# A change to a kernel

A Trainium2 kernel in raw Bass. Each change is traced through the code before it is run; then its result is given, and at the end why.

## The inputs

From the reference program:

~~~python
D_MODEL = 1024
BATCH = 1
SEQ = 1024
DEPTH = 2
DEC_BATCH = 8
DEC_SEQ = 16
PAST_LEN = 512
CHUNK = 64
QBLOCK = 128
EPS = 1e-6
NEG = -1e30
CONV_W = 256
CONV_K = 3
MLA_HEADS = 4
Q_LORA = 256
KV_LORA = 128
QK_NOPE = 128
QK_ROPE = 64
V_HEAD = 128
MLA_W = MLA_HEADS * V_HEAD
MLA_THETA = 10000.0
MLA_SCALE = (QK_NOPE + QK_ROPE) ** -0.5
SWA_HEADS = 4
SWA_KV_HEADS = 2
SWA_G = SWA_HEADS // SWA_KV_HEADS
SWA_HD = 64
SWA_W = SWA_HEADS * SWA_HD
WINDOW = 128
SWA_CACHE = WINDOW - CHUNK
SWA_THETA = 150000.0
D_MIX = CONV_W + MLA_W + SWA_W
IN_SIZES = (CONV_W, CONV_W, CONV_W, CONV_W,
            Q_LORA, KV_LORA, QK_ROPE, MLA_W,
            SWA_HEADS * SWA_HD, SWA_KV_HEADS * SWA_HD, SWA_KV_HEADS * SWA_HD, SWA_W)
D_IN = sum(IN_SIZES)
kernel_name = "hybrid_stream_conv_mla_swasink_step"
_drawn_inputs = setup_inputs
def setup_inputs(seed: int = 0) -> dict:
    key = jax.random.key(seed)
    ks = jax.random.split(key, 21)
    def nrm(k, shape, scale):
        return jax.random.normal(k, shape, jnp.float32) * scale
    return {
        "x_prompt": nrm(ks[0], (BATCH, SEQ, D_MODEL), 1.0),
        "x_sample": nrm(ks[1], (DEC_BATCH, DEC_SEQ, D_MODEL), 1.0),
        "c_prompt": nrm(ks[2], (BATCH, D_MODEL), 1.0),
        "c_sample": nrm(ks[3], (DEC_BATCH, D_MODEL), 1.0),
        "cache_conv": nrm(ks[4], (DEPTH, DEC_BATCH, CONV_K - 1, CONV_W), 1.0),
        "cache_mla_ckv": nrm(ks[5], (DEPTH, DEC_BATCH, PAST_LEN, KV_LORA), 1.0),
        "cache_mla_krope": nrm(ks[6], (DEPTH, DEC_BATCH, PAST_LEN, QK_ROPE), 1.0),
        "cache_swa_k": nrm(ks[7], (DEPTH, DEC_BATCH, SWA_CACHE, SWA_KV_HEADS, SWA_HD), 1.0),
        "cache_swa_v": nrm(ks[8], (DEPTH, DEC_BATCH, SWA_CACHE, SWA_KV_HEADS, SWA_HD), 1.0),
        "norm_g": 1.0 + nrm(ks[9], (DEPTH, D_MODEL), 0.05),
        "w_mod": nrm(ks[10], (DEPTH, D_MODEL, 3 * D_MODEL), D_MODEL ** -0.5),
        "b_mod": nrm(ks[11], (DEPTH, 3 * D_MODEL), 0.01),
        "w_in": nrm(ks[12], (DEPTH, D_MODEL, D_IN), D_MODEL ** -0.5),
        "conv_w": nrm(ks[13], (DEPTH, CONV_K, CONV_W), CONV_K ** -0.5),
        "q_norm_g": 1.0 + nrm(ks[14], (DEPTH, Q_LORA), 0.05),
        "kv_norm_g": 1.0 + nrm(ks[15], (DEPTH, KV_LORA), 0.05),
        "w_uq": nrm(ks[16], (DEPTH, Q_LORA, MLA_HEADS * (QK_NOPE + QK_ROPE)), Q_LORA ** -0.5),
        "w_ukv": nrm(ks[17], (DEPTH, KV_LORA, MLA_HEADS * (QK_NOPE + V_HEAD)), KV_LORA ** -0.5),
        "swa_sink": nrm(ks[18], (DEPTH, SWA_HEADS), 1.0),
        "w_out": nrm(ks[19], (DEPTH, D_MIX, D_MODEL), D_MIX ** -0.5),
        "final_norm_g": 1.0 + nrm(ks[20], (D_MODEL,), 0.05),
    }
def setup_inputs(seed=0):
    import zlib
    import numpy as np
    out = dict(_drawn_inputs(seed))
    spreads = {}
    factors = {'cache_mla_krope': 3.418, 'q_norm_g': 8.0, 'swa_sink': 8.0}
    for name, (base, spread) in spreads.items():
        noise = np.random.default_rng([zlib.crc32(name.encode()), seed]).standard_normal(out[name].shape)
        drawn = base * np.exp(spread * noise) if base else spread * noise
        out[name] = __import__('jax').numpy.asarray(drawn.astype(out[name].dtype))
    for name, factor in factors.items():
        out[name] = (out[name] * factor).astype(out[name].dtype)
    return out
~~~

## The kernel

This version passes the check below. Parts that the changes do not touch are left out, as marked.

~~~python
import numpy as np
import concourse.bass as bass
from concourse import mybir
F32 = mybir.dt.float32
F32R = mybir.dt.float32r
BF16 = mybir.dt.bfloat16
ACT = mybir.ActivationFunctionType
ALU = mybir.AluOpType
AX = mybir.AxisListType
P = 128
D = 1024
KD = D // P
DEPTH = 2
SEQ, NB, TS = 1024, 8, 16
NTOK = SEQ + NB * TS
TILES = NTOK // P
ST = TILES - 1
PAST = 512
BLK = 384
NBLK = NTOK // BLK
# ... lines 21 to 23 left out
HEADS = 4
# ... lines 25 to 31 left out
NIN, NOUT = 2 * len(PAIRS), KD
# ... lines 33 to 40 left out
def plan_loads(last):
# ... lines 42 to 53 left out
    for x, slot in zip(loads, slots):
        landed[slot] += 16 * {"out": 3, "again": 3}.get(x[0], 2 if x in (("in", CV_H), ("next", 0)) else 1)
        plan[x] = (slot, landed[slot])
    plan[("in", 0)], plan[("in", 1)] = (0, 0), (1, 0)
    return loads, plan, landed
# ... lines 59 to 67 stand in the diff
        nonlocal job, unit
        units = len(keys)
        groups.append(dict(kind=kind, idx=idx, jobs=list(range(job, job + jobs)), keys=keys,
# ... lines 71 to 80 stand in the diff
UNIT_OF = {n: g for g in GROUPS for n in g["units"]}
# ... lines 82 to 97 stand in the diff
    SLOT_FREE[_j] = GROUP_OF[_same[-1]]["units"][-1] if _same else None
def plan_steps():
    steps, done, row = [], {"exp": -1, "norm": -1, "turn": -1, "scores": -1}, None
    def put(what, i):
        steps.append((what, i))
        if what in done:
            done[what] = i
    def exps(upto):
        while done["exp"] < min(upto, done["scores"]):
            j = done["exp"] + 1
            if SLOT_FREE[j] is not None and SLOT_FREE[j] > done["turn"]:
                return
            put("exp", j)
    def norms(upto):
# ... lines 112 to 178 stand in the diff
DVE_STEPS, ACT_STEPS = 196, 50
class Signal:
    def __init__(self, nc, name, per, first=0):
        self.sem, self.per, self.name, self.first = nc.alloc_semaphore(name), per, name, first
    def at(self, layer, k):
        return layer * self.per + k + self.first
class Lane:
    def __init__(self, eng, layer, own=None):
        self.eng, self.layer, self.own, self.count = eng, layer, own, {}
    def link(self, ins, sig=None):
        sig = sig or self.own
        ins.then_inc(sig.sem, 1)
        begun = sig.per - sig.first if self.layer == -1 else 0
        self.count[sig.name] = self.count.get(sig.name, begun) + 1
        self.eng.wait_ge(sig.sem, sig.at(self.layer, self.count[sig.name]))
def build(nc, io):
    H_AT, X_AT, G_AT, RAW_AT, SPL_AT, TAB_AT, ZT_AT, SM_AT = (
        0, 73728, 115200, 152064, 168448, 184832, 194048, 203424)
    base = -(-nc.sbuf_base // 32) * 32
    def at(name, off, shape, dt=F32):
        return nc.alloc_sbuf_tensor_at(name, shape, dt, offset=base + off)
# ... lines 200 to 204 left out
    cq = at("cq", X_AT, [P, 2, NTOK])
    ckvT = at("ckvT", X_AT + 9216, [P, NTOK])
    ckv = at("ckv", X_AT + 13824, [P, TILES, P])
    krT = at("krT", X_AT + 18432, [P, NTOK])
# ... lines 209 to 215 stand in the diff
    w_hi = [at(f"w_hi{s}", SPL_AT + 8192 * s, [P, KD, P], F32R) for s in range(2)]
    w_lo = [at(f"w_lo{s}", SPL_AT + 8192 * s + 4096, [P, KD, P], F32R) for s in range(2)]
    for s in range(4):
# ... lines 219 to 227 left out
    w_uv = at("w_uv", ZT_AT + 4608, [P, HEADS, P])
# ... lines 229 to 235 left out
    qas = at("qas", ZT_AT + 2048, [P, NB, 64])
# ... lines 237 to 241 left out
    probs_lo = at("probs_lo", H_AT, [P, 6, 1024])
    probs_hi = at("probs_hi", X_AT + 23040, [P, 2, 1024])
    qa = at("qa", H_AT + 24576, [P, HEADS, NTOK])
    qr = at("qr", H_AT + 43008, [P, 2, NTOK])
# ... lines 246 to 254 stand in the diff
    sv_half = [at("sv_half0", X_AT + 13824, [P, 4, P]), at("sv_half1", X_AT + 15872, [P, 3, P])]
    probs_p = [at(f"probs_p{i}", TAB_AT + 2048 * i, [P, HEADS, P]) for i in range(2)]
    pT_p = [at(f"pT_p{i}", TAB_AT + 4096 + 2048 * i, [P, 2, 2 * P]) for i in range(2)]
    small = [SM_AT]
# ... lines 259 to 268 left out
    mod = sm("mod", [P, 3, KD, 1 + NB])
# ... lines 270 to 282 left out
    qrs = sm("qrs", [P, PAIRS_S, 64])
# ... lines 284 to 299 left out
    psum = nc.alloc_psum_tensor("psum", [P, 8, 512], F32)
# ... lines 301 to 310 left out
    mlc_in = [sg(f"mla_cache_landed{b}", 16 * 3) for b in range(PAIRS_S)]
# ... lines 312 to 354 left out
    q_lo = sg("queries_lo_ready", ST - SPLIT_FROM)
# ... lines 356 to 359 left out
    qa_c = sg("q_latent_copied_by_scalar", HEADS * NBLK // 2)
    qa_v = sg("q_latent_copied_by_vector", HEADS * NBLK // 2)
    qas_ok = sg("q_latent_sample_ready", 2)
    qrs_ok = sg("q_rope_sample_ready", 1)
    score = sg("scores_ready", NJOBS)
    negmax = sg("negmax_ready", NJOBS)
    expd = sg("exp_ready", NJOBS)
    p_ok = sg("probs_ready", NJOBS)
    pt_T = sg("probs_turned", NUNITS)
    pt_c = [sg("probs_turned_copied_by_scalar", COPIER.count(0)), sg("probs_turned_copied_by_vector", COPIER.count(1))]
    pv = sg("values_weighted", NUNITS)
# ... lines 371 to 379 left out
    ol_c = sg("latent_out_copied", len(GROUPS))
    conv_ok = sg("convolution_gated", 1)
    uv_mm = sg("mla_out_summed", TILES)
    uv_ok = sg("mla_gated", TILES)
# ... lines 384 to 415 left out
    def tile(t):
        return slice(t * P, (t + 1) * P)
# ... lines 418 to 421 left out
    HALVES = (slice(0, 64), slice(64, 128))
# ... lines 423 to 440 left out
            return s, src, lambda w: w[:, :, :].rearrange("p k (a d) -> p k a d", a=2)
        return s, r[:, :, (c % 2) * P:(c % 2 + 1) * P], lambda w: w[:, :, :]
    def job_width(j):
# ... lines 444 to 453 stand in the diff
    local_t = psum[:, 6:8, 2 * P:4 * P]
    local_v = psum[:, 6, 2 * P:4 * P]
    with nc.Block() as block:
        @block.sync
        def _(sp):
            sp.dma_start(ident[:], io["c_ident"]).then_inc(s_const.sem, 16)
            sp.dma_start(masks_f[:], io["c_masks"]).then_inc(s_const.sem, 16)
            sp.dma_start(crow[0:1, :], io["c_prompt"]).then_inc(s_c.sem, 16)
            sp.dma_start(crow[1:1 + NB, :], io["c_sample"]).then_inc(s_c.sem, 16)
# ... lines 463 to 465 left out
            sp.dma_start(tok[:, ST, :], io["x_sample"].rearrange("b t d -> (b t) d")).then_inc(s_tok[2].sem, 16)
            def load_pair(layer, i, slot):
                c0, w = PAIRS[i]
                src = io["w_in"][layer].rearrange("(k p) n -> p k n", p=P)[:, :, c0:c0 + w]
                for ks in ((slice(4, 8), slice(0, 4)) if i == CV_H else (slice(0, KD),)):
                    sp.dma_start(raw[:, slot, ks, 0:w], src[:, ks]).then_inc(w_in[slot].sem, 16)
            def load_vectors(layer):
                sp.dma_start(vectors[:], io["vectors"][layer]).then_inc(vec_in.sem, 16)
            load_vectors(0)
            for half in range(2):
                src = io["w_mod"][0].rearrange("(k p) n -> p k n", p=P)
                for i in range(2):
                    for a in range(2):
                        at_ = D * a + 512 * half
# ... lines 480 to 482 left out
            sp.dma_start(tab[:], io["c_rope"][0]).then_inc(tab_in.sem, 16)
# ... lines 484 to 487 left out
            def layer(L, last):
                lane = Lane(sp, L)
                loads, plan, _ = plans[last]
                def free(x):
                    kind, i = x
                    if kind in ("in", "out", "again"):
                        sp.wait_ge(lo_w.sem, lo_w.at(lane.layer, 2 * i + {"in": 0, "out": NIN, "again": NIN + NOUT}[kind]))
                    elif kind == "uq":
                        sp.wait_ge(qr_mm.sem, qr_mm.at(lane.layer, 2 * NBLK))
# ... lines 497 to 502 left out
                def load(x):
                    kind, i = x
                    slot = plan[x][0]
                    before = [y for y in [("in", 0), ("in", 1)] + loads[:loads.index(x)] if plan[y][0] == slot][-1]
                    free(before)
                    sem = w_in[slot].sem
                    if kind in ("gate", "next"):
                        lm, col = (L, 2 * D + 256 * i) if kind == "gate" else (L + 1, 256 * i)
                        src = io["w_mod"][lm].rearrange("(k p) n -> p k n", p=P)[:, :, col:col + 256]
                        for ks in ((slice(4, 8), slice(0, 4)) if col == 0 else (slice(0, KD),)):
                            sp.dma_start(raw[:, slot, ks], src[:, ks]).then_inc(sem, 16)
# ... lines 514 to 517 left out
                    elif kind == "ukv":
                        sp.dma_start(w_qkT[:], io["w_qkT"][L]).then_inc(sem, 16)
                    elif kind == "uq":
                        sp.dma_start(w_uqr[:], io["w_uqr"][L]).then_inc(sem, 16)
                    else:
                        cols = slice(256 * i, 256 * i + 256)
                        src = io["w_out"][L, 0:768].rearrange("(k p) n -> p k n", p=P)[:, :, cols]
                        for kv in range(2):
                            src2 = io["w_out"][L, 768 + 128 * kv:896 + 128 * kv].rearrange(
                                "(g p) n -> p g n", g=2)[:, :, cols]
                            sp.dma_start(raw[HALVES[kv], slot, 6:8, :], src2).then_inc(sem, 16)
                        sp.dma_start(raw[:, slot, 0:6, :], src).then_inc(sem, 16)
                def rope_table(which, used):
# ... lines 531 to 545 stand in the diff
                        rope_table(1, 1)
                    elif x_ == ("in", CV_H):
                        sp.wait_ge(svt_c.sem, svt_c.at(lane.layer, 3))
                        for i, w in enumerate((4, 3)):
# ... lines 550 to 553 left out
                for i in range(2):
                    sp.dma_start(sv_s[i][0:CH], io["cache_swa_v"][L, i]).then_inc(sws_in.sem, 16)
                    for j in range(4):
                        b = 4 * i + j
                        sp.dma_start(sv_s[i][CH:OWN_KEYS, j, :], sv[TS * b:TS * b + TS, ST, :]).then_inc(sws_in.sem, 16)
                sp.wait_ge(score_p.sem, score_p.at(lane.layer, 6))
                sp.dma_start(sk_s[:], io["cache_swa_kT"][L]).then_inc(sws_in.sem, 16)
                load(("uq", 0))
                load(("ukv", 0))
                sp.wait_ge(lat_ok.sem, lat_ok.at(lane.layer, 2 * NBLK))
                sp.dma_start(io["mla_ckvT"][L], ckvT[:]).then_inc(outs.sem, 16)
                sp.dma_start(io["mla_kropeT"][L], krT[0:64, :]).then_inc(outs.sem, 16)
                sp.dma_start(io["swa_kT"][L], skT[:, SEQ - CH:NTOK]).then_inc(outs.sem, 16)
                sp.dma_start(io["swa_v"][L], sv[:, ST - 1:TILES, :]).then_inc(outs.sem, 16)
                sp.wait_ge(z_dve.sem, z_dve.at(lane.layer, 2 * CV_B + 1))
                sp.dma_start(io["conv_stateT"][L], state[:]).then_inc(outs.sem, 16)
                sp.wait_ge(pv_p.sem, pv_p.at(lane.layer, TILES))
                rope_table(0, 4)
                sp.wait_ge(conv_ok.sem, conv_ok.at(lane.layer, 1))
# ... lines 573 to 579 stand in the diff
                    todo.append((when[before], load, x_))
                for _, do, what in sorted(todo, key=lambda e: e[0]):
                    do(what)
# ... lines 583 to 589 left out
                if last:
                    sp.dma_start(fing[:], io["final_norm_g"].unsqueeze(0).broadcast_to([P, D])).then_inc(s_fing.sem, 16)
# ... lines 592 to 595 left out
                sp.dma_start(tab[:], io["c_rope"][0]).then_inc(tab_in.sem, 16)
# ... lines 597 to 620 left out
        def _(pool):
# ... lines 622 to 662 left out
        def _(pe):
# ... lines 664 to 748 left out
            def layer(L, last):
                lane = Lane(pe, L)
                plan = plans[last][1]
                def modulation(kind, i, sig):
                    s, count = plan[(kind, i)]
                    pe.wait_ge(w_in[s].sem, w_in[s].at(lane.layer, count))
# ... lines 755 to 766 left out
                def chunk(c, s):
                    pe.wait_ge(lo_w.sem, lo_w.at(lane.layer, c - 1))
                    pe.wait_ge(z_dve.sem, z_dve.at(lane.layer, c - 1))
                    products(s, [(n, 3 * s + n) for n in range(NBLK)], range(KD)).then_inc(z_done.sem, 1)
# ... lines 771 to 790 left out
                def first_out():
                    pe.wait_ge(lo_w.sem, lo_w.at(lane.layer, NIN))
                    pe.wait_ge(z_dve.sem, z_dve.at(lane.layer, NIN))
                    for n in range(2):
                        for half in range(2):
                            pe.wait_ge(lo_h.sem, lo_h.at(lane.layer, 2 + 2 * n + half + 1))
                            for s in range(2):
# ... lines 798 to 803 stand in the diff
                    s = k % 2
                    products(w_slot(NIN + k), [(n, 3 * s + n) for n in range(2)], range(KD)).then_inc(z_done.sem, 1)
                def out_b(j, spread=False):
                    k = ORDER_B[j]
                    c = NIN + k + (NOUT if j >= 6 else 0)
                    if j == 0:
                        pe.wait_ge(lo_h.sem, lo_h.at(lane.layer, 2 + 2 * NBLK))
# ... lines 811 to 853 left out
                def local_scores(t):
# ... lines 855 to 868 left out
                    for i in range(2 if t < ST else 0):
                        for a in range(2):
# ... lines 871 to 873 left out
                            for kv, half in enumerate(HALVES):
                                to = local_s[HALVES[a], kv, P * i:P * i + P]
# ... lines 876 to 890 left out
                def local_weigh(t):
# ... lines 892 to 894 left out
                    for b in range(NB if t == ST else 0):
                        i, j = divmod(b, 4)
                        for kv, half in enumerate(HALVES):
                            to = local_v[half, :].rearrange("p (g t) -> p g t", g=2)[:, :, TS * b:TS * b + TS]
# ... lines 899 to 917 left out
                def query_weights(k):
                    if k == 0:
                        s, count = plan[("ukv", 0)]
# ... lines 921 to 946 left out
                s_uq, count = plan[("uq", 0)]
                pe.wait_ge(w_in[s_uq].sem, w_in[s_uq].at(lane.layer, count))
# ... lines 949 to 977 left out
                def all_latent_queries():
                    for copied in (qa_c, qa_v):
                        pe.wait_ge(copied.sem, copied.at(lane.layer, HEADS * NBLK // 2))
                bank7 = [qa_v, HEADS * NBLK // 2]
                def free_bank7():
                    pe.wait_ge(bank7[0].sem, bank7[0].at(lane.layer, bank7[1]))
# ... lines 984 to 994 stand in the diff
                            half = HALVES[i % 2]
                            all_latent_queries()
                            pe.matmul(out[:, 0:w], qa[:, i, tile(t)], ckvT[:, 0:w], start=True, stop=False)
                            pe.matmul(out[:, 0:w], qr[half, i // 2, tile(t)], krT[half, 0:w], start=False, stop=False)
                        elif i == 0:
                            pe.wait_ge(key_lo.sem, key_lo.at(lane.layer, 2))
                            pe.wait_ge(q_st.sem, q_st.at(lane.layer, t - SPLIT_FROM + 1))
                        for a in range(0, w if t >= SPLIT_FROM else 0, 512):
                            b = min(a + 512, w)
                            for n, (q, k) in enumerate(((qa_hi[t % 2][:, i, :], ckv_hi), (qa_hi[t % 2][:, i, :], ckv_lo),
                                                        (qa_lo[t % 2][:, i, :], ckv_hi),
                                                        (qst[t % 2][:, i % 2, i // 2, :], kr_hi),
                                                        (qst[t % 2][:, i % 2, i // 2, :], kr_lo))):
                                pe.matmul(out[:, a:b], q, k[:, a:b], start=(n == 0), stop=(n == 4 and b < w))
                        mm = pe.matmul(out[:, w - CH:w], half_rows[0:1, :], band_mask[0:1, :],
                                       start=False, stop=True)
                    else:
                        pe.wait_ge(mlc_in[t].sem, mlc_in[t].at(lane.layer, 16 * 3))
# ... lines 1013 to 1022 stand in the diff
                                           block_mask, start=False, stop=True)
                    mm.then_inc(score.sem, 1)
                def turn_probs(n):
# ... lines 1026 to 1031 left out
                    if i == 0:
                        pe.wait_ge(p_ok.sem, p_ok.at(lane.layer, g["jobs"][-1] + 1))
# ... lines 1034 to 1036 left out
                            mm = pe.transpose(out[:, tile(k % 4)], probs(g["jobs"][0])[:, tile(k)], ident[:])
                    else:
                        for h in range(HEADS):
                            mm = pe.transpose(out[:, tile(h)], probs(g["jobs"][h])[:, tile(i)], ident[:])
                    mm.then_inc(pt_T.sem, 1)
                def weigh(n):
                    g = UNIT_OF[n]
                    i = g["units"].index(n)
                    gi = GROUPS.index(g)
                    last_one = i == len(g["units"]) - 1
                    if i == 0 and gi:
                        pe.wait_ge(ol_c.sem, ol_c.at(lane.layer, gi))
                    pe.wait_ge(pt_c[COPIER[n]].sem, pt_c[COPIER[n]].at(lane.layer, COPIES[n]))
                    if g["kind"] == "mla_s":
                        if i == 0:
                            mm = pe.matmul(psum[:, 6, 0:P], ckv[:, ST, :], pT[:, n % 3, 0:P], start=True, stop=False)
# ... lines 1053 to 1059 stand in the diff
                        mm = pe.matmul(psum[:, 6, :], ckv[:, g["keys"][i], :], pT[:, n % 3, :], start=(i == 0), stop=last_one)
# ... lines 1061 to 1073 stand in the diff
                rows = 0
                for what, i in STEPS:
                    if what == "scores":
# ... lines 1077 to 1100 left out
                for k in range(2, NOUT):
                    if k == 5:
                        pe.wait_ge(uv_ok.sem, uv_ok.at(lane.layer, TILES))
# ... lines 1104 to 1121 left out
        def _(act):
# ... lines 1123 to 1139 left out
            def modulate(lane, n, half):
                cols = slice(n * BLK, min(n * BLK + BLK, SEQ))
                ks = slice(4 * half, 4 * half + 4)
                act.wait_ge(scaled_x.sem, scaled_x.at(lane.layer, 3 + 2 * half + n if n < 2 else half + 1))
                for k in range(4 * half, 4 * half + 4):
                    ins = act.activation(h_hi[:, k, cols], scaled[:, k, cols], ACT.Identity, bias=mod[:, 0, k, 0:1])
                if n == NBLK - 1:
                    act.wait_ge(h_smp.sem, h_smp.at(lane.layer, half + 1))
                    ins = act.activation(h_hi[:, ks, SEQ:NTOK], scaled[:, ks, SEQ:NTOK], ACT.Copy)
# ... lines 1149 to 1157 left out
            for c in range(2):
                _, src, view = w_views(c, False)
# ... lines 1160 to 1168 left out
            def layer(L, last):
# ... lines 1170 to 1174 left out
                def rotate(src, pick, sig):
                    for i, (a, b) in enumerate(QUADS):
                        ins = act.activation(pick(rot[a:a + 32, :]), src[b:b + 32], ACT.Copy)
# ... lines 1178 to 1265 left out
                def exps(j):
                    s = slot_of(j)
                    act.wait_ge(negmax.sem, negmax.at(lane.layer, j + 1))
                    if SLOT_FREE[j] is not None:
                        act.wait_ge(pt_T.sem, pt_T.at(lane.layer, SLOT_FREE[j] + 1))
                    lane.link(act.activation(p_view(j), s_view(j), ACT.Exp, bias=nmax[:, s, 0:1], scale=MLA_SCALE,
                                             accum_out=psum_p[:, s, 0:1]), expd)
# ... lines 1273 to 1291 stand in the diff
                    lane.link(act.activation(ckv_hi[:], ckvT[:], ACT.Copy), key_hi)
# ... lines 1293 to 1299 stand in the diff
                    act.wait_ge(qa_v.sem, qa_v.at(lane.layer, HEADS * NBLK // 2))
                    lane.link(act.activation(qa_hi[t % 2][:], qa[:, :, tile(t)], ACT.Copy))
                    for a, half in enumerate(HALVES):
                        lane.link(act.activation(qst[t % 2][half, a], qr[half, :, tile(t)], ACT.Copy), q_hi if a else None)
                def stack_q(t):
                    act.wait_ge(q_lo.sem, q_lo.at(lane.layer, t - SPLIT_FROM + 1))
# ... lines 1306 to 1308 left out
                for what, i in STEPS:
# ... lines 1310 to 1317 left out
                    elif what == "copy" and COPIER[i] == 0:
                        act.wait_ge(pt_T.sem, pt_T.at(lane.layer, i + 1))
                        if i >= 3:
                            act.wait_ge(pv.sem, pv.at(lane.layer, i - 2))
# ... lines 1322 to 1335 stand in the diff
                act.wait_ge(lo_h.sem, lo_h.at(lane.layer, 2 + 2 * NBLK))
                for c in range(NIN + 2, NIN + 6):
                    split_w(c)
# ... lines 1339 to 1378 left out
        def _(dve):
# ... lines 1380 to 1382 left out
            dve.tensor_tensor(pick[:], ident[:, 0:1 + NB], ident[:, 32:33 + NB], ALU.add).then_inc(s_pick.sem, 1)
# ... lines 1384 to 1388 left out
            dve.scalar_tensor_tensor(csil[:], csil[:], 1.0, crow[:], ALU.add, ALU.mult).then_inc(s_cs.sem, 1)
# ... lines 1390 to 1430 left out
            def x_scale(lane, n, half):
                dve.wait_ge(bc_x.sem, bc_x.at(lane.layer, n + 2 if n < 2 else 1))
                cols = slice(n * BLK, min(n * BLK + BLK, SEQ))
                r = psum[:, 6 + n % 2, 0:BLK]
                ks = slice(4 * half, 4 * half + 4)
                for k in range(4 * half, 4 * half + 4):
                    ins = dve.scalar_tensor_tensor(scaled[:, k, cols], x[:, k, cols], amul[:, k, 0:1],
# ... lines 1438 to 1452 left out
            def lo_x(lane, n, half):
                ks = slice(4 * half, 4 * half + 4)
                cols = slice(n * BLK, min(n * BLK + BLK, SEQ))
                dve.wait_ge(hi_h.sem, hi_h.at(lane.layer, 9 + 2 * half + n if n < 2 else half + 1))
                for k in range(4 * half, 4 * half + 4):
                    ins = dve.scalar_tensor_tensor(h_lo[:, k, cols], scaled[:, k, cols], mod[:, 0, k, 0:1],
                                                   h_hi[:, k, cols].bitcast(F32), ALU.add, ALU.subtract)
                if n == NBLK - 1:
                    ins = dve.tensor_tensor(h_lo[:, ks, SEQ:NTOK], scaled[:, ks, SEQ:NTOK],
# ... lines 1462 to 1487 left out
            def layer(L, last):
# ... lines 1489 to 1492 left out
                cp = lambda *a, sig=None: lane.link(dve.tensor_copy(*a), sig)
                def split_w(c, load=None):
                    _, src, view = w_views(c, last, load)
# ... lines 1496 to 1534 left out
                for c in range(NIN):
# ... lines 1536 to 1567 left out
                    elif pair == CV_C:
                        up, us = u[:, j, 0:2 + SEQ], u[:, j, 2 + SEQ:].rearrange("p (b t) -> p b t", t=TS + 2)
# ... lines 1570 to 1628 left out
                for m in range(4):
                    latent_query(2 * m + 1)
# ... lines 1631 to 1647 stand in the diff
                    lane.link(dve.tensor_reduce(smax[:, s, 0:1], s_view(j), AX.X, ALU.max))
                    ts(nmax[:, s, 0:1], smax[:, s, 0:1], -MLA_SCALE, None, ALU.mult, sig=negmax)
                def normalise(j):
                    s = slot_of(j)
                    dve.wait_ge(expd.sem, expd.at(lane.layer, j + 1))
                    lane.link(dve.reciprocal(rinv[:, s, 0:1], psum_p[:, s, 0:1]))
                    ts(p_view(j), p_view(j), rinv[:, s, 0:1], None, ALU.mult, sig=p_ok)
                def gate_mla(t):
                    g = mix[:, 2:6, tile(t)]
                    stt(g, psum[:, 7, :].rearrange("p (h t) -> p h t", h=HEADS), 0.5, g, ALU.mult, ALU.mult, sig=uv_ok)
                n_uv = turned_rows = 0
                for what, i in STEPS:
# ... lines 1660 to 1663 left out
                    elif what == "split_q":
                        dve.wait_ge(q_hi.sem, q_hi.at(lane.layer, i - SPLIT_FROM + 1))
                        if i > SPLIT_FROM:
                            dve.wait_ge(q_st.sem, q_st.at(lane.layer, i - SPLIT_FROM))
                        tt(qa_lo[i % 2][:], qa[:, :, tile(i)], qa_hi[i % 2][:].bitcast(F32), ALU.subtract)
# ... lines 1669 to 1674 stand in the diff
                        normalise(i)
                    elif what == "split":
                        split_w(i)
                    elif what == "copy" and COPIER[i] == 1:
                        dve.wait_ge(pt_T.sem, pt_T.at(lane.layer, i + 1))
                        if i >= 3:
                            dve.wait_ge(pv.sem, pv.at(lane.layer, i - 2))
                        w = P if i == UNIT_OF[i]["units"][0] and UNIT_OF[i]["kind"] == "mla_s" else 512
                        cp(pT[:, i % 3, 0:w], psum[:, 5, 0:w], sig=pt_c[1])
# ... lines 1684 to 1690 stand in the diff
                        else:
                            dve.wait_ge(next_mm.sem, next_mm.at(lane.layer, i - N_GATE + 1))
                        cp(modrow[:], psum[:, 7, 0:256], sig=row_c)
                    elif what == "modT" and (i < N_GATE or not last):
# ... lines 1695 to 1697 left out
                        if i < N_GATE:
                            m = i
                            tt(mod[:, 2, 2 * m:2 * m + 2], sums,
                               spread(vec[:, V_BMOD + 16 + 2 * m:V_BMOD + 18 + 2 * m], 1 + NB), ALU.add, sig=gate_c)
                        else:
                            m = i - N_GATE
# ... lines 1704 to 1709 stand in the diff
                def residual_a(k):
                    dve.wait_ge(z_done.sem, z_done.at(lane.layer, NIN + k + 1))
# ... lines 1712 to 1788 left out
def constants():
    masks = np.zeros((NB, 3 * P + CH), np.float32)
    for b in range(NB):
        own = np.arange(P) // TS == b
# ... lines 1793 to 1807 left out
def kernel(**inputs):
# ... lines 1809 to 1811 left out
    arrays, io = {}, {}
# ... lines 1813 to 1833 left out
    for name, a in named.items():
        arrays[f"in_{name}"] = a
        io[name] = nc.dram_tensor(f"in_{name}", a.shape, mybir.dt.from_np(a.dtype), kind="ExternalInput").ap()
    for name, shape in _OUTS:
        io[name] = nc.dram_tensor(f"out_{name}", shape, F32, kind="ExternalOutput").ap()
# ... lines 1839 to 1849 left out
~~~

## The check

Each version is built for the chip and then run in the instruction-level simulator with its race detector on. The run must end, and the outputs must be finite and agree with the reference within bounds. A version can fail by a data race, a semaphore race, a deadlock, NaN or inf, wrong values, a read of memory that it has not written, or a refusal by the build. The simulator fills memory that was never written with NaN and refuses most reads of bytes that still belong to an earlier tile.

## Change 1, to the kernel above

~~~diff
--- before.py
+++ after.py
@@ -59,9 +59,12 @@
 V_G, V_BMOD, V_QG, V_KVG, V_CONV, V_ROWS = 0, 8, 32, 34, 35, 41
 V_SINK = V_ROWS + 2 * 2 * NB
 V_ALL = V_SINK + 2 * HEADS
-SLOTS = 8
+SLOTS = 9
 SPLIT_FROM = 3
 PAIRS_S = NB // 2
+ORDER = (("p", 2), ("p", 0), ("p", 1), ("p", 3), ("s", 0), ("p", 4), ("s", 1), ("p", 5), ("s", 2), ("p", 6), ("s", 3),
+         ("p", 7))
+P_ORDER = [i for kind, i in ORDER if kind == "p"]
 def plan_attention():
     groups, job, unit = [], 0, 0
     def add(kind, idx, jobs, keys):
@@ -71,10 +74,11 @@
                            units=list(range(unit, unit + units))))
         job += jobs
         unit += units
-    for t in range(ST):
-        add("mla_p", t, HEADS, list(range(t + 1)))
-    for b in range(PAIRS_S):
-        add("mla_s", b, 1, ["own", "past"])
+    for kind, i in ORDER:
+        if kind == "p":
+            add("mla_p", i, HEADS, list(range(i + 1)))
+        else:
+            add("mla_s", i, 1, ["own", "past"])
     return groups, job, unit
 GROUPS, NJOBS, NUNITS = plan_attention()
 GROUP_OF = {j: g for g in GROUPS for j in g["jobs"]}
@@ -82,16 +86,26 @@
 COPIER = [n % 2 for n in range(NUNITS)]
 COPIES = [COPIER[:n + 1].count(COPIER[n]) for n in range(NUNITS)]
 LAST = len(GROUPS) - 1
-MOD_AT = {(1, 1): 0, (2, 1): 1, (3, 1): 2, (3, 3): 3, (4, 1): 4, (4, 3): 5, (5, 1): 6, (5, 3): 7, (6, 1): 8,
-          (6, 4): 9, (7, 1): 10, (7, 4): 11}
+MOD_AT = {(0, 1): 0, (2, 1): 1, (3, 1): 2, (3, 3): 3, (5, 1): 4, (5, 3): 5, (7, 1): 6, (7, 3): 7, (7, 5): 8,
+          (9, 1): 9, (9, 3): 10, (9, 5): 11}
+INDEX = {key: gi for gi, key in enumerate(ORDER)}
+SPLIT_AT = {INDEX["p", t] - 2: t for t in range(SPLIT_FROM, ST)}
+UP_OF = [gi for gi, (kind, i) in enumerate(ORDER) if kind == "p" or i == PAIRS_S - 1]
 LOCAL_FROM = 2 * CV_H - 2
 OWN_KEYS = CH + TS
 def slot_of(j):
     g = GROUP_OF[j]
     i = g["jobs"].index(j)
     if g["kind"] == "mla_p":
-        return ((2, 3, 6, 7), (4, 5, 0, 1))[g["idx"] % 2][i]
-    return 2 + g["idx"] % 2
+        return ((2, 3, 6, 7), (4, 5, 0, 1))[side(g["idx"])][i]
+    return SLOTS - 1
+def side(t):
+    return P_ORDER.index(t) % 2
+def banks_of(j):
+    small = sum(HEADS for t in P_ORDER[:4])
+    return (j % 4,) if j < small else (2 * (j % 2), 2 * (j % 2) + 1)
+BANKS_FREE = {_j: max((_i for _i in range(_j) if set(banks_of(_i)) & set(banks_of(_j))), default=None)
+              for _j in range(NJOBS)}
 SLOT_FREE = {}
 for _j in range(NJOBS):
     _same = [i for i in range(_j) if slot_of(i) == slot_of(_j)]
@@ -112,67 +126,67 @@
         while done["norm"] < min(upto, done["exp"]):
             put("norm", done["norm"] + 1)
     def scores():
-        g = GROUP_OF[done["scores"] + 1]
-        if g["kind"] == "mla_p" and g["idx"] >= SPLIT_FROM and g["jobs"][0] == done["scores"] + 1:
-            put("stack_q", g["idx"])
         put("scores", done["scores"] + 1)
         put("maxima", done["scores"])
-    scores()
-    scores()
-    while done["scores"] <= GROUPS[0]["jobs"][-1]:
-        exps(done["scores"] - 1)
+    def may_score():
+        j = done["scores"] + 1
+        return j < NJOBS and (BANKS_FREE[j] is None or BANKS_FREE[j] <= done["exp"])
+    def turn(n):
+        if done["turn"] < n:
+            put("turn", n)
+            put("copy", n)
+    for j in range(GROUPS[1]["jobs"][-1] + 1):
         scores()
-    exps(GROUPS[0]["jobs"][-1])
+        exps(j)
+        norms(j - 1)
     norms(GROUPS[0]["jobs"][-1])
     for gi, g in enumerate(GROUPS):
-        ahead = GROUPS[gi + 1]["jobs"][-1] + 1 if gi < LAST else NJOBS - 1
-        js = list(range(done["scores"] + 1, min(ahead, NJOBS - 1) + 1))
         units = g["units"]
-        at = [len(units) * i // len(js) for i in range(len(js))]
-        if gi == 1:
-            put("split_keys", 0)
-        if SPLIT_FROM <= gi + 2 < ST:
-            put("split_q", gi + 2)
+        ahead = min(GROUPS[gi + 1]["jobs"][-1] + 1 if gi < LAST else NJOBS, NJOBS - 1)
+        js = range(done["scores"] + 1, ahead + 1)
+        at = [max(len(units) - 1, 1) * i // len(js) for i in range(len(js))]
+        if gi in SPLIT_AT:
+            put("split_q", SPLIT_AT[gi])
         for q, n in enumerate(units):
-            if q == 0:
-                for _ in range(at.count(0)):
-                    exps(done["scores"] - 1)
+            for _ in range(at.count(q)):
+                exps(done["scores"])
+                if may_score():
                     scores()
-                put("turn", n)
-                put("copy", n)
-                if gi and GROUPS[gi - 1]["kind"] == "mla_p":
-                    put("up", gi - 1)
-            else:
-                for _ in range(at.count(q)):
-                    if done["exp"] < done["scores"] - 1:
-                        exps(done["scores"] - 1)
-                    if done["exp"] >= done["scores"] - 1:
-                        scores()
-                if (gi, q) in MOD_AT:
-                    put("mod", MOD_AT[gi, q])
-                    row = MOD_AT[gi, q]
-            if q + 1 < len(units):
-                put("turn", n + 1)
-                put("copy", n + 1)
+            if (gi, q) in MOD_AT:
+                put("mod", MOD_AT[gi, q])
+                row = MOD_AT[gi, q]
+            turn(n)
+            if gi == 1:
+                put("split_keys", 0)
+            if gi == 2 and q == 0:
+                put("samples", 0)
+            if n < units[-1]:
+                turn(n + 1)
+            elif gi < LAST and done["exp"] >= GROUPS[gi + 1]["jobs"][-1]:
+                norms(GROUPS[gi + 1]["jobs"][-1])
+                turn(n + 1)
+            if q == 0 and gi - 1 in UP_OF:
+                put("up", gi - 1)
             put("weigh", n)
             if n == units[-1]:
                 put("out", gi)
+            if q == 0 and gi in SPLIT_AT:
+                put("stack_q", SPLIT_AT[gi])
             if row is not None and ((gi, q) not in MOD_AT or n == units[-1]):
                 put("modT", row)
                 row = None
             before = done["exp"]
             exps(done["scores"])
             norms(before)
-        while js and done["scores"] < js[-1]:
-            exps(done["scores"] - 1)
+            if gi == LAST and q in (3, 5):
+                put("split", NIN + q // 4)
+        while done["scores"] < ahead:
+            exps(done["scores"])
+            assert may_score()
             scores()
         if gi < LAST:
             exps(GROUPS[gi + 1]["jobs"][-1])
             norms(GROUPS[gi + 1]["jobs"][-1])
-        if gi == LAST - 1:
-            put("split", NIN)
-            put("split", NIN + 1)
-    put("up", LAST)
     return steps
 STEPS = plan_steps()
 N_STORES = 5
@@ -209,7 +223,7 @@
     sqT = at("sqT", X_AT + 23040, [P, 2, NTOK])
     skT = at("skT", X_AT + 32256, [P, NTOK])
     sv = at("sv", X_AT + 36864, [P, TILES, P])
-    ckv_c = [at(f"ckv_c{i}", a, [P, 2, 4, P]) for i, a in enumerate((X_AT, X_AT + 32256, H_AT + 24576, H_AT + 28672))]
+    ckv_c = [at(f"ckv_c{i}", a, [P, 2, 4, P]) for i, a in enumerate((X_AT, X_AT + 32256))]
     mix = at("mix", G_AT, [P, KD, NTOK])
     tok = at("tok", G_AT, [P, TILES, D])
     raw = at("raw", RAW_AT, [P, 2, KD, 256])
@@ -246,9 +260,11 @@
     pT = at("pT", H_AT + 52224, [P, 3, 512])
     oL = at("oL", H_AT + 58368, [P, 2, HEADS, P])
     ckvT_c = [at(f"ckvT_c{i}", a, [P, 2, 512])
-              for i, a in enumerate((H_AT + 62464, H_AT + 66560, H_AT + 32768, H_AT + 36864))]
+              for i, a in enumerate((H_AT + 62464, H_AT + 66560))]
     krT_c = [at(f"krT_c{i}", a, [P, 512])
-             for i, a in enumerate((X_AT + 4096, X_AT + 6144, H_AT + 43008, H_AT + 45056))]
+             for i, a in enumerate((X_AT + 4096, X_AT + 6144))]
+    probs_s = at("probs_s", SPL_AT + 12288, [P, 640])
+    oL_s = [at(f"oL_s{i}", a, [P, 2, P]) for i, a in enumerate((X_AT + 8192, X_AT + 31232))]
     sk_s = at("sk_s", X_AT + 32256, [P, NB, OWN_KEYS])
     sq_s = at("sq_s", X_AT + 17408, [P, NB, 2 * TS])
     sv_s = [at(f"sv_s{i}", a, [P, 4, P]) for i, a in enumerate((X_AT + 13824, X_AT + 36864))]
@@ -444,10 +460,11 @@
         g = GROUP_OF[j]
         return P * len(g["keys"]) if g["kind"] == "mla_p" else 640
     def s_view(j):
-        return psum[:, 2 * (j % 2):2 * (j % 2) + 2, :].rearrange("p a b -> p (a b)")[:, 0:job_width(j)]
+        b = banks_of(j)
+        return psum[:, b[0]:b[-1] + 1, :].rearrange("p a b -> p (a b)")[:, 0:job_width(j)]
     def probs(j):
         s = slot_of(j)
-        return probs_lo[:, s, :] if s < 6 else probs_hi[:, s - 6, :]
+        return probs_lo[:, s, :] if s < 6 else probs_hi[:, s - 6, :] if s < 8 else probs_s
     def p_view(j):
         return probs(j)[:, 0:job_width(j)]
     local_s = psum[:, 6:8, 0:2 * P]
@@ -531,15 +548,16 @@
                     sp.wait_ge(roped.sem, roped.at(lane.layer, used))
                     sp.dma_start(tab[:], io["c_rope"][which]).then_inc(tab_in.sem, 16)
                 def cache(b):
+                    s = b % 2
                     if b == 0:
                         sp.wait_ge(qa_mm.sem, qa_mm.at(lane.layer, HEADS * NBLK))
                     elif b == 1:
                         sp.wait_ge(outs.sem, outs.at(lane.layer, 16 * N_STORES))
                     else:
-                        sp.wait_ge(q_lo.sem, q_lo.at(lane.layer, ST - SPLIT_FROM))
-                    sp.dma_start(ckvT_c[b][:], io["cache_mla_ckvT"][L, b]).then_inc(mlc_in[b].sem, 16)
-                    sp.dma_start(krT_c[b][:], io["cache_mla_kropeT"][L, b]).then_inc(mlc_in[b].sem, 16)
-                    sp.dma_start(ckv_c[b][:], io["cache_mla_ckv"][L, b]).then_inc(mlc_in[b].sem, 16)
+                        sp.wait_ge(pv.sem, pv.at(lane.layer, GROUPS[INDEX["s", b - 2]]["units"][-1] + 1))
+                    sp.dma_start(ckvT_c[s][:], io["cache_mla_ckvT"][L, b]).then_inc(mlc_in[b].sem, 16)
+                    sp.dma_start(krT_c[s][:], io["cache_mla_kropeT"][L, b]).then_inc(mlc_in[b].sem, 16)
+                    sp.dma_start(ckv_c[s][:], io["cache_mla_ckv"][L, b]).then_inc(mlc_in[b].sem, 16)
                 for x_ in loads[:len(PAIRS) - 2]:
                     load(x_)
                     if x_ == ("in", S_Q):
@@ -573,7 +591,7 @@
                 sp.dma_start(w_uv[:], io["w_uv"][L]).then_inc(w_uv_in.sem, 16)
                 when = {("gate", r) if r < N_GATE else ("next", r - N_GATE): gi + q / 16 for (gi, q), r in MOD_AT.items()}
                 when.update({("uq", 0): -2, ("ukv", 0): -3})
-                todo = [(at_, cache, b) for b, at_ in enumerate((-1, -0.9, ST - 2.7, ST - 2.7))]
+                todo = [(at_, cache, b) for b, at_ in enumerate((-1, -0.9, INDEX["s", 0] + 0.9, INDEX["s", 1] + 0.9))]
                 for x_ in [x for x in loads if x[0] in ("gate", "next") or x in (("out", 0), ("out", 1))]:
                     slot = plan[x_][0]
                     before = [y for y in loads[:loads.index(x_)] if plan[y][0] == slot][-1]
@@ -798,6 +816,8 @@
                                 mm = products(s, [(n, 3 * s + n)], HALF_K[half])
                                 if n == 1 and half == 1:
                                     mm.then_inc(z_done.sem, 1)
+                                if n == half == s == 0:
+                                    up_values(LAST)
                 def out_a(k):
                     pe.wait_ge(lo_w.sem, lo_w.at(lane.layer, NIN + k - 1))
                     pe.wait_ge(z_dve.sem, z_dve.at(lane.layer, NIN + k - 1))
@@ -984,11 +1004,12 @@
                 def scores(j):
                     g = GROUP_OF[j]
                     t, i = g["idx"], g["jobs"].index(j)
-                    if j >= 2:
-                        pe.wait_ge(expd.sem, expd.at(lane.layer, j - 1))
+                    if BANKS_FREE[j] is not None:
+                        pe.wait_ge(expd.sem, expd.at(lane.layer, BANKS_FREE[j] + 1))
                     else:
                         pe.wait_ge(roped.sem, roped.at(lane.layer, 4 + 2 * NBLK))
-                    out = psum[:, 2 * (j % 2):2 * (j % 2) + 2, :].rearrange("p a b -> p (a b)")
+                    b0 = banks_of(j)
+                    out = psum[:, b0[0]:b0[-1] + 1, :].rearrange("p a b -> p (a b)")
                     if g["kind"] == "mla_p":
                         w = (t + 1) * P
                         if t < SPLIT_FROM:
@@ -1013,10 +1034,10 @@
                         pe.wait_ge(qas_ok.sem, qas_ok.at(lane.layer, 2))
                         for a, e in ((0, 512), (512, 640)):
                             for s, half in enumerate(HALVES):
-                                keys = ckvT_c[t][:, s, :] if a == 0 else ckvT[:, SEQ:NTOK]
+                                keys = ckvT_c[t % 2][:, s, :] if a == 0 else ckvT[:, SEQ:NTOK]
                                 pe.matmul(out[half, a:e], qas[:, 2 * t + s, :], keys, start=True, stop=False)
                             for s, half in enumerate(HALVES):
-                                keys = krT_c[t][half, :] if a == 0 else krT[half, SEQ:NTOK]
+                                keys = krT_c[t % 2][half, :] if a == 0 else krT[half, SEQ:NTOK]
                                 mm = pe.matmul(out[half, a:e], qrs[half, t, :], keys, start=False, stop=(a == 0))
                         for s, half in enumerate(HALVES):
                             mm = pe.matmul(out[half, 512:640], own8[:, TS * (2 * t + s):TS * (2 * t + s) + 1].broadcast_to([NB, 64]),
@@ -1053,7 +1074,7 @@
                         else:
                             for r in range(2):
                                 for k in range(4):
-                                    mm = pe.matmul(psum[:, 6, 64 * r:64 * r + 64], ckv_c[g["idx"]][:, r, k, :],
+                                    mm = pe.matmul(psum[:, 6, 64 * r:64 * r + 64], ckv_c[g["idx"] % 2][:, r, k, :],
                                                    pT[:, n % 3, P * k + 64 * r:P * k + 64 * r + 64],
                                                    start=False, stop=(r == 1 and k == 3))
                     else:
@@ -1061,13 +1082,14 @@
                     mm.then_inc(pv.sem, 1)
                 mla_done = [0]
                 def up_values(gi):
-                    slot = GROUPS[gi]["idx"] % 2 if GROUPS[gi]["kind"] == "mla_p" else 0
+                    g = GROUPS[gi]
                     if mla_done[0] == 0:
                         pe.wait_ge(w_uv_in.sem, w_uv_in.at(lane.layer, 16))
                     pe.wait_ge(ol_c.sem, ol_c.at(lane.layer, gi + 1))
                     free_bank7()
                     for h in range(HEADS):
-                        mm = pe.matmul(psum[:, 7, tile(h)], w_uv[:, h, :], oL[:, slot, h, :], start=True, stop=True)
+                        o = oL[:, side(g["idx"]), h, :] if g["kind"] == "mla_p" else oL_s[h // 2][:, h % 2, :]
+                        mm = pe.matmul(psum[:, 7, tile(h)], w_uv[:, h, :], o, start=True, stop=True)
                     mm.then_inc(uv_mm.sem, 1)
                     mla_done[0] += 1
                     bank7[:] = [uv_ok, mla_done[0]]
@@ -1273,19 +1295,18 @@
                 def out(g):
                     act.wait_ge(pv.sem, pv.at(lane.layer, g["units"][-1] + 1))
                     if g["kind"] == "mla_p":
-                        if g["idx"] >= 2:
-                            act.wait_ge(uv_mm.sem, uv_mm.at(lane.layer, g["idx"] - 1))
-                        lane.link(act.activation(oL[:, g["idx"] % 2], psum[:, 6, :].rearrange("p (h t) -> p h t", h=HEADS),
+                        at_ = P_ORDER.index(g["idx"])
+                        if at_ >= 2:
+                            act.wait_ge(uv_mm.sem, uv_mm.at(lane.layer, at_ - 1))
+                        lane.link(act.activation(oL[:, at_ % 2], psum[:, 6, :].rearrange("p (h t) -> p h t", h=HEADS),
                                                  ACT.Copy), ol_c)
                     else:
-                        if g["idx"] == 0:
-                            act.wait_ge(uv_mm.sem, uv_mm.at(lane.layer, ST - 1))
-                        for s in range(2):
-                            b = 2 * g["idx"] + s
+                        cols = slice(2 * TS * g["idx"], 2 * TS * (g["idx"] + 1))
+                        for j in range(2):
                             lane.link(act.activation(
-                                oL[:, 0].rearrange("p (j a) t -> p a j t", a=2)[:, :, :, TS * b:TS * b + TS],
-                                psum[:, 6, 64 * s:64 * s + 64].rearrange("p (a j t) -> p a j t", a=2, j=2), ACT.Copy),
-                                ol_c if s else None)
+                                oL_s[j][:, :, cols].rearrange("p a (s t) -> p a s t", s=2),
+                                psum[:, 6, 0:P].rearrange("p (s a j t) -> p j a s t", s=2, a=2, j=2)[:, j], ACT.Copy),
+                                ol_c if j else None)
                 def split_keys():
                     act.wait_ge(roped.sem, roped.at(lane.layer, 4 + 2 * NBLK))
                     act.wait_ge(qa_mm.sem, qa_mm.at(lane.layer, HEADS * NBLK))
@@ -1293,7 +1314,7 @@
                     lane.link(act.activation(kr_hi[:], krT[:], ACT.Copy), key_hi)
                 def split_q(t):
                     if t - 2 >= SPLIT_FROM:
-                        act.wait_ge(score.sem, score.at(lane.layer, GROUPS[t - 2]["jobs"][-1] + 1))
+                        act.wait_ge(score.sem, score.at(lane.layer, GROUPS[INDEX["p", t - 2]]["jobs"][-1] + 1))
                     elif t % 2 == 1:
                         act.wait_ge(pv_p.sem, pv_p.at(lane.layer, TILES))
                         act.wait_ge(outs.sem, outs.at(lane.layer, 16 * N_STORES))
@@ -1322,14 +1343,17 @@
                         w = P if i == UNIT_OF[i]["units"][0] and UNIT_OF[i]["kind"] == "mla_s" else 512
                         lane.link(act.activation(pT[:, i % 3, 0:w], psum[:, 4 + i % 2, 0:w], ACT.Copy), pt_c[0])
                     elif what == "split":
+                        act.wait_ge(score.sem, score.at(lane.layer, NJOBS))
                         split_w(i)
                     elif what == "out":
                         out(GROUPS[i])
-                act.wait_ge(uv_mm.sem, uv_mm.at(lane.layer, TILES))
+                act.wait_ge(pt_T.sem, pt_T.at(lane.layer, NUNITS))
                 act.wait_ge(outs.sem, outs.at(lane.layer, 16 * N_STORES))
-                act.wait_ge(uv_ok.sem, uv_ok.at(lane.layer, TILES))
+                act.wait_ge(uv_ok.sem, uv_ok.at(lane.layer, TILES - 1))
                 act.wait_ge(qrs_ok.sem, qrs_ok.at(lane.layer, 1))
                 for n in range(NBLK):
+                    if n == NBLK - 1:
+                        act.wait_ge(uv_ok.sem, uv_ok.at(lane.layer, TILES))
                     for half in range(2):
                         ks = slice(4 * half, 4 * half + 4)
                         lane.link(act.activation(h_hi[:, ks, blk(n)], mix[:, ks, blk(n)], ACT.Copy), hi_h)
@@ -1631,17 +1655,18 @@
                     rope_query(2 + m)
                 for m in range(4, 6):
                     latent_query(2 * m + 1)
-                for s, half in enumerate(HALVES):
+                def sample_queries():
+                    for s, half in enumerate(HALVES):
+                        for a in range(2):
+                            ins = dve.tensor_copy(
+                                qrs[half, :, 32 * a:32 * a + 32].rearrange("p b (j t) -> p b j t", j=2),
+                                qr[HALVES[a], :, SEQ:NTOK].rearrange("p j (b s t) -> p s b j t", s=2, t=TS)[:, s])
+                            lane.link(ins, qrs_ok if s and a else None)
+                    dve.wait_ge(qa_c.sem, qa_c.at(lane.layer, HEADS * NBLK // 2))
                     for a in range(2):
-                        ins = dve.tensor_copy(
-                            qrs[half, :, 32 * a:32 * a + 32].rearrange("p b (j t) -> p b j t", j=2),
-                            qr[HALVES[a], :, SEQ:NTOK].rearrange("p j (b s t) -> p s b j t", s=2, t=TS)[:, s])
-                        lane.link(ins, qrs_ok if s and a else None)
-                dve.wait_ge(qa_c.sem, qa_c.at(lane.layer, HEADS * NBLK // 2))
-                for a in range(2):
-                    cp(qas[:, :, 32 * a:32 * a + 32].rearrange("p b (j t) -> p b j t", j=2),
-                       qa[:].rearrange("p (j a) t -> p a j t", a=2)[:, a, :, SEQ:NTOK]
-                       .rearrange("p j (b t) -> p b j t", t=TS), sig=qas_ok)
+                        cp(qas[:, :, 32 * a:32 * a + 32].rearrange("p b (j t) -> p b j t", j=2),
+                           qa[:].rearrange("p (j a) t -> p a j t", a=2)[:, a, :, SEQ:NTOK]
+                           .rearrange("p j (b t) -> p b j t", t=TS), sig=qas_ok)
                 def maxima(j):
                     s = slot_of(j)
                     dve.wait_ge(score.sem, score.at(lane.layer, j + 1))
@@ -1669,6 +1694,8 @@
                         for a, half in enumerate(HALVES):
                             tt(qr_lo[half], qr[half, :, tile(i)], qst[i % 2][half, a].bitcast(F32), ALU.subtract,
                                sig=q_lo if a else None)
+                    elif what == "samples":
+                        sample_queries()
                     elif what == "maxima":
                         maxima(i)
                     elif what == "norm":
@@ -1684,7 +1711,7 @@
                     elif what == "up":
                         n_uv += 1
                         dve.wait_ge(uv_mm.sem, uv_mm.at(lane.layer, n_uv))
-                        gate_mla(n_uv - 1)
+                        gate_mla(GROUPS[i]["idx"] if GROUPS[i]["kind"] == "mla_p" else ST)
                     elif what == "mod" and (i < N_GATE or not last):
                         if i < N_GATE:
                             dve.wait_ge(gate_mm.sem, gate_mm.at(lane.layer, i + 1))
@@ -1704,6 +1731,9 @@
                             cp(mod[:, m // 4, 2 * (m % 4):2 * (m % 4) + 2], sums, sig=next_c)
                 for n in range(NBLK):
                     for half in range(2):
+                        if n == 0 and half == 1:
+                            dve.wait_ge(uv_mm.sem, uv_mm.at(lane.layer, TILES))
+                            gate_mla(P_ORDER[-1])
                         lo(lane, n, half, mix, 2 + 2 * n + half + 1)
                 for c in range(NIN + 2, NIN + 6):
                     split_w(c)
~~~

### Trace

1. The diff in order.
- Constants: SLOTS 9; ORDER/P_ORDER; groups interleave prompt tiles and sample pairs.
- MOD_AT is re-keyed; SPLIT_AT and UP_OF are new. `slot_of` uses `side`, and samples take slot 8.
- `banks_of`/`BANKS_FREE` give one score bank per job for jobs below 16, and bank pairs afterwards.
- plan_steps: `stack_q` no longer precedes its scores, `split_keys` moves behind `turn`, and `samples` is new.
- Buffers: cache buffers are halved (`ckv_c`, `ckvT_c`, `krT_c`); new `probs_s` and `oL_s`.
- SP: `cache(b)` for b>=2 waits on `pv`; `todo` times change.
- PE: `first_out` calls `up_values(LAST)`; scores wait on `BANKS_FREE`; `t % 2` caches; `oL_s` reads.
- ACT: `out`, `split_q`, the `split` wait and the tail waits change.
- DVE: `sample_queries` moves into the steps, `gate_mla` takes the tile, and the last gate sits in the tail.

2. Numbers. Groups are 0:p2, 1:p0, 2:p1, 3:p3, 4:s0, 5:p4, 6:s1, 7:p5, 8:s2, 9:p6, 10:s3, 11:p7. Jobs: p2 0-3, p0 4-7, p1 8-11, p3 12-15, s0 16, p4 17-20, and so on to NJOBS=36. Units: p2 0-2, p0 3, p1 4-5, p3 6-9, s0 10-11, to NUNITS=44. SPLIT_AT = {1:3, 3:4, 5:5, 7:6, 9:7}.

3. Banks. Jobs 0-15 have widths 384, 128, 256, 512, each at most one 2 KiB bank. Job 16 takes banks (0,1), and BANKS_FREE[16]=13; job 17 takes (2,3), and BANKS_FREE[17]=15. Exps run in order on ACT with linked completion, so the largest index covers both banks. Jobs 0 to 3 have no predecessor and wait on `roped.at(4 + 2 * NBLK)`; `all_latent_queries()` adds qa_c and qa_v. That part holds.

4. Slots. p2 uses (2,3,6,7), p0 (4,5,0,1), p1 again (2,3,6,7). SLOT_FREE[8] is unit 2, so exp 8 must follow turn 2, and `exps` tests `SLOT_FREE[j] > done["turn"]`. That closes.

5. plan_steps start. The first loop runs j=0..7: scores j, exp j, norm j-1. State: scores 7, exp 7, norm 6.

6. gi=0. `ahead` = 7+1 = 8, js=[8], at=[0]. q=0: BANKS_FREE[8]=4 <= 7, so scores 8; turn 0, copy 0, turn 1, copy 1, weigh 0; exp 8 is held by turn 1 < 2; norm 7. q=1: mod 0, turn 2, copy 2, weigh 1, exp 8. q=2: exp 8 >= 7, so turn 3 and copy 3; weigh 2, out 0, modT, norm 8. State: scores 8, exp 8, turn 3.

7. gi=1 (p0, the single unit 3). `ahead` = GROUPS[2]["jobs"][-1] + 1 = 12, js = 9,10,11,12. `at` = `max(len(units) - 1, 1) * i // len(js)` = 1*i//4 = 0 four times. `split_q 3` is put first. Four trips at q=0: scores 9; exp 9, scores 10; exp 10, scores 11; exp 11, then `may_score` for job 12: banks (0,), BANKS_FREE[12]=8 <= 11, true. So `scores 12` and `maxima 12` are put. Only afterwards come: turn 3 (already done), `split_keys 0`, norms to 11, turn 4, copy 4, `up 0`, `weigh 3`, `out 1`, `stack_q 3`.

8. Does job 12 need anything from those later steps? Job 12 is tile 3, i=0, and `t >= SPLIT_FROM`. The PE branch reads `elif i == 0: pe.wait_ge(key_lo.sem, key_lo.at(lane.layer, 2))` and `pe.wait_ge(q_st.sem, q_st.at(lane.layer, t - SPLIT_FROM + 1))`, so q_st must reach 1. Its operands `qst`, `ckv_hi`, `kr_hi` are made by split_keys, split_q and stack_q.

9. Who raises q_st? The signalling line of `stack_q` (1306-1308) is left out, but the function is on ACT, waits for q_lo, and is the step the old plan put directly before such scores. On ACT, in STEPS order, `stack_q 3` comes after `out 1`. `out` begins with `act.wait_ge(pv.sem, pv.at(lane.layer, g["units"][-1] + 1))`, pv >= 4, which needs `weigh 3`. PE issues `weigh 3` after `scores 12`. So PE scores 12 waits for q_st, held behind ACT out 1, which waits for PE weigh 3, behind scores 12: a cycle.

10. Could an earlier pv increment satisfy out 1? Before scores 12, PE has issued weigh 0, 1, 2: pv is 3 in layer 0. No.

11. Is there a second way round? DVE `maxima 12` waits score >= 13 and stands before `split_keys`; key_lo is the low half of the keys, and its DVE lines are left out. ACT key_hi for it comes from `split_keys`, which ACT can reach. If DVE makes key_lo in STEPS order, PE also waits on DVE and DVE on PE. This second cycle is not needed for the finding.

12. Did the old plan have this? There `put("stack_q", ...)` came just before `put("scores", ...)`, and split_keys before any score of the group. The removed lines carried exactly this order. The order repeats: gi=3 has js=[17], at=[0], and job 17 is tile 4's head, scored before turn 7, weigh 6 and stack_q 4.

13. Could anything fail before that point? Jobs 0-11 touch only banks 0-3 and slots with closed guards; the units turned before `scores 12` are 0-3. `probs_s`, `oL_s` and the two-deep caches are not yet in use for computing; cache b=0 waits for qa_mm and b=1 for outs, as before. `oL` for p2 and p0 uses sides 0 and 1 with no reuse yet. `qas` and `qrs` are first read at job 16, after `samples` at gi=2. No assertion of the planner is reached with a false value up to here: the `while` body does not run for gi 0 or 1.

14. Rest, briefly. `cache(2)` waits for pv of s0's last unit, after which both the scores and the weighing of s0 have ended. `oL_s` copies use rearranged views of 2x2x2x16 columns per partition, legal PSUM reads for ACT. `up_values(LAST)` after the first output product waits for ol_c and bank 7; DVE gates it at n=0, half=1.

15. Weighing. The cycle between PE `scores 12` and ACT `out 1` is fixed by program order in layer 0 and does not depend on timing. It comes before any new buffer is exercised. The forecast is a hang, with PE on q_st and ACT on pv.

Verdict before the run: it deadlocks (chance of passing: 4 in 100).

### Result

The version deadlocked.

~~~text
DeadlockException: Deadlock detected!
simulate(): machine quiescent with 8 timeline(s) still parked — deadlock:
  Core 0: DVE waits for PE, PE waits for DVE.
  The program has branches, so an instruction said to be still to come may never run.
  Core 0: DVE is stuck at I-9633 (TensorReduce, kernel.py:1673): scores_ready (Sem163) is 12 and must be >= 13. PE I-2389 (Matmult, kernel.py:1030) adds 1 on each pass of its loop, and PE is stuck in that loop at I-2502; 71 more instructions would add to it.
  Core 0: PE is stuck at I-2502 (EventSemaphore, just before kernel.py:1029): keys_lo_ready (Sem152) is 0 and must be >= 2. DVE I-9638 (TensorTensor, kernel.py:1514) would add 1, but comes 3 instructions after I-9633, where DVE is stuck; 3 more instructions would add to it.
  Core 0: ACT is stuck at I-7578 (EventSemaphore, just before kernel.py:1344): probs_turned (Sem167) is 4 and must be >= 5. PE I-2444 (Matmult, kernel.py:1061) adds 1 on each pass of its loop, and PE is stuck in that loop at I-2502; 87 more instructions would add to it.
  Core 0: PL is stuck at I-528 (TensorTensor, kernel.py:649): x_squared (Sem115) is 8 and must be >= 10. ACT I-7894 (Activation, kernel.py:1157) would add 1, but comes 167 instructions after I-7578, where ACT is stuck; 31 more instructions would add to it.
  Core 0: SP is stuck at I-267 (DMACopy, kernel.py:530): gate_summed (Sem123) is 1 and must be >= 2. PE I-2462 (Matmult, kernel.py:775) adds 1 on each pass of its loop, and PE is stuck in that loop at I-2
~~~

## Trying a fix

Steps 7 and 11 found it: `keys_lo_ready` 0 of 2 holds PE in scores 12; `scores_ready` 12 of 13 holds DVE in maxima 12. Job 16 likewise precedes `samples`, job 17 `stack_q 4`. Using `(i + 1)` in `at` defers each group's last score behind them, with no added waits.

~~~diff
--- before.py
+++ after.py
@@ -145,5 +145,5 @@
         ahead = min(GROUPS[gi + 1]["jobs"][-1] + 1 if gi < LAST else NJOBS, NJOBS - 1)
         js = range(done["scores"] + 1, ahead + 1)
-        at = [max(len(units) - 1, 1) * i // len(js) for i in range(len(js))]
+        at = [max(len(units) - 1, 1) * (i + 1) // len(js) for i in range(len(js))]
         if gi in SPLIT_AT:
             put("split_q", SPLIT_AT[gi])
~~~

Job 12 falls to the closing `while`, after `split_keys` and `stack_q 3`; job 16 falls to q=1 of group 2, after `samples`; jobs 17, 22, 27 and 32 fall to the last unit, after their `stack_q`. Replaying the planner to job 35, every `may_score` holds and eight `up` steps remain. Left-out waits and the first real use of `probs_s`, `oL_s` and the shared caches are the remaining risk; a pass is more likely than not. Chance of passing: 75 in 100.

The patched version passed the check.

The run confirms that the check passes with the new `at`; it tests none of the deferrals singly, and the patched version was not run on a chip. The fault is cured with more order than needed: jobs 8, 17, 21, 22, 26, 31 and 35 move later too, though none of them needed it. "defers each group's last score behind them" is too wide: job 8, the score of group 0, still precedes `split_keys`, `samples` and every `stack_q`, and needs none of them; group 11 scores nothing. `may_score` still tests only banks; a `stack_q` and `samples` test belongs there.

## Why change 1 failed

The rule comes from the code and the message: each engine meets its waits in its own program order, so a step that feeds a score must stand, on its own engine, ahead of any step that waits for that score or for something that PE issues after it. Before the change, `split_keys` was put before the group's scores and `stack_q` directly before the tile's first.

A chip would hang as well; the Trainium skill's page on debugging hangs lists unsatisfiable semaphore waits as a cause.

The trace in hindsight. The forecast was right. Steps 7 and 8 decided it, but the trace led with the `stack_q` cycle; the reported one is step 11's, held there as conditional because the DVE lines were left out. The message settles that doubt.

Step 13: "first read at job 16, after `samples`" is false. Group 2 puts jobs 13 to 16 at q=0, before `samples`, so `qas_ok` forms a third cycle (no run showed it alone).

Step 15: "PE on q_st and ACT on pv" is false. PE waits on key_lo, ACT on probs_turned.

Step 9 rested on left-out `stack_q` lines. By the printed planner, the patched version puts `stack_q 3` before job 12 and `samples` before job 16, so it has neither that cycle nor the third.

To carry over. When a change reorders a shared step list, check for each score job that every step producing its waited semaphores stands, on its own engine, before any step that waits for that job or for something that PE issues after it. Putting the producer before the score in the list, as the old plan did, is enough for this but is not required.
